# A change to a kernel

A Trainium2 kernel in raw Bass for eight cores. Each change is traced through the code before it is run; then its result is given, and at the end why.

## The inputs

From the reference program:

~~~python
D_MODEL = 1024
BATCH = 2
SEQ = 8192
DEPTH = 1
CHUNK = 64
LEFT_CHUNKS = 8
BAND_CHUNKS = LEFT_CHUNKS + 1
POOL_WIDTH = D_MODEL // 2
POOL_WINDOWS = (2, 4, 8, 16)
N_POOL_GROUPS = len(POOL_WINDOWS)
POOL_GROUP = POOL_WIDTH // N_POOL_GROUPS
N_HEADS = 8
HEAD_DIM = 64
ATTN_WIDTH = N_HEADS * HEAD_DIM
MAX_REL = 64
D_FF = 2816
N_BRANCHES = 2
IN_WIDTH = POOL_WIDTH + 3 * ATTN_WIDTH
EPS = 1e-6
kernel_name = "hybrid_pool_chunkattn_macaron"
def setup_inputs(seed: int = 0) -> dict:
    key = jax.random.key(seed)
    ks = jax.random.split(key, 24)
    L, D = DEPTH, D_MODEL
    gain = lambda k, n: 1.0 + 0.05 * jax.random.normal(k, (L, n), jnp.float32)
    return {
        "x": _normal(ks[0], (BATCH, SEQ, D), 1.0),
        "ffn1_norm": gain(ks[1], D),
        "ffn1_w_gate": _normal(ks[2], (L, D, D_FF), D ** -0.5),
        "ffn1_w_up": _normal(ks[3], (L, D, D_FF), D ** -0.5),
        "ffn1_w_down": _normal(ks[4], (L, D_FF, D), D_FF ** -0.5),
        "mix_norm": gain(ks[5], D),
        "w_in": _normal(ks[6], (L, D, IN_WIDTH), D ** -0.5),
        "pool_w": _normal(ks[7], (L, N_POOL_GROUPS, POOL_GROUP, POOL_GROUP), POOL_GROUP ** -0.5),
        "pool_scale": 1.0 + 0.1 * jax.random.normal(ks[8], (L, POOL_WIDTH), jnp.float32),
        "rel_bias": _normal(ks[9], (L, N_HEADS, 2 * MAX_REL + 1), 0.1),
        "w_branch_pool": _normal(ks[10], (L, POOL_WIDTH, D), POOL_WIDTH ** -0.5),
        "w_branch_attn": _normal(ks[11], (L, ATTN_WIDTH, D), ATTN_WIDTH ** -0.5),
        "w_gate": _normal(ks[12], (L, D, N_BRANCHES * D), D ** -0.5),
        "b_gate": _normal(ks[13], (L, N_BRANCHES * D), 0.02),
        "w_out": _normal(ks[14], (L, D, D), D ** -0.5),
        "ffn2_norm": gain(ks[15], D),
        "ffn2_w_gate": _normal(ks[16], (L, D, D_FF), D ** -0.5),
        "ffn2_w_up": _normal(ks[17], (L, D, D_FF), D ** -0.5),
        "ffn2_w_down": _normal(ks[18], (L, D_FF, D), D_FF ** -0.5),
        "final_norm": 1.0 + 0.05 * jax.random.normal(ks[19], (D,), jnp.float32),
    }
~~~

## The kernel

This version passes the check below. Parts that the changes do not touch are left out, as marked.

~~~python
import contextlib
import itertools
import numpy as np
import concourse.bass as bass
import concourse.mybir as mybir
from concourse.bass_utils import run_bass_kernel_spmd
F32 = mybir.dt.float32
BF16 = mybir.dt.bfloat16
AF = mybir.ActivationFunctionType
ALU = mybir.AluOpType
D = 1024
DFF = 2816
NJ = DFF // 128
# ... lines 14 to 28 left out
def _def_slots():
    for f in (1, 2):
        for jp in range(NJ // 2):
            SLOT_SIZES[f"GU{f}_{jp}"] = 4096
        for m in range(8):
            SLOT_SIZES[f"DN{f}_{m}"] = DFF
    for cq in range(3):
        SLOT_SIZES[f"IN{cq}"] = 4096
    SLOT_SIZES["INV"] = 4096
    SLOT_SIZES["PW"] = 512
# ... lines 39 to 56 left out
def _build_wst(inp):
    wst = np.empty((128, WST_TOT), np.float32)
    def put(name, arr):
        o, n = SLOT_OFF[name]
        assert arr.shape == (128, n), (name, arr.shape, n)
        wst[:, o:o + n] = arr
    for f, pre in ((1, "ffn1"), (2, "ffn2")):
        wg, wu, wd = inp[pre + "_w_gate"][0], inp[pre + "_w_up"][0], inp[pre + "_w_down"][0]
        for jp in range(NJ // 2):
# ... lines 66 to 69 left out
            put(f"GU{f}_{jp}", np.concatenate(parts, axis=1))
        for m in range(8):
            put(f"DN{f}_{m}", _colchunk(wd, m * 128))
    w_in = inp["w_in"][0]
    for cq in range(3):
        put(f"IN{cq}", np.concatenate([_colchunk(w_in, (4 * cq + c) * 128) for c in range(4)], axis=1))
    put("INV", _colchunk(w_in, 1536, 512))
    put("PW", inp["pool_w"][0].transpose(1, 0, 2).reshape(128, 512))
    wgt, wbp, wba = inp["w_gate"][0], inp["w_branch_pool"][0], inp["w_branch_attn"][0]
    for mq in range(2):
        put(f"GA{mq}", np.concatenate([_colchunk(wgt, (4 * mq + c) * 128) for c in range(4)], axis=1))
    for mq in range(4):
# ... lines 82 to 84 left out
        put(f"GB{mq}", np.concatenate(parts, axis=1))
    w_out = inp["w_out"][0]
    for mq in range(2):
        put(f"WO{mq}", np.concatenate([_colchunk(w_out, (4 * mq + c) * 128) for c in range(4)], axis=1))
# ... lines 89 to 94 left out
    cv[:, C_GF:C_GF + 8] = inp["final_norm"].reshape(8, 128).T
    cv[:, C_PS:C_PS + 4] = inp["pool_scale"][0].reshape(4, 128).T
    cv[:, C_BG:C_BG + 16] = inp["b_gate"][0].reshape(16, 128).T
    rb = inp["rel_bias"][0]
    cv[:, C_CB:C_CB + 8] = np.broadcast_to(rb[:, 128][None, :], (128, 8))
    k = np.arange(128)[:, None]
    q = np.arange(128)[None, :]
    bt = np.empty((128, 8, 256), np.float32)
    for t in range(2):
        idx = np.clip(128 * t + q - k, -64, 64) + 64
        bt[:, :, t * 128:(t + 1) * 128] = rb[:, idx].transpose(1, 0, 2)
    return cv, bt.reshape(128, 2048)
def _core_consts(t0):
    msk = np.zeros((128, 256), np.float32)
    msk[64:128, 0:64] = NEG
    invc = np.empty((128, 4, 16), np.float32)
    tpos = t0 + np.arange(16)
    for g, w in enumerate(WINDOWS):
        invc[:, g, :] = (1.0 / np.minimum(tpos + 1, w))[None, :]
    hflag = np.full((128, 64), 1.0 if t0 > 0 else 0.0, np.float32)
    ones = np.ones((128, 64), np.float32)
    return np.concatenate([msk, invc.reshape(128, 64), hflag, ones], axis=1)
class Count:
    def __init__(self, sem, table):
        self.sem, self.table, self.found, self.n = sem, table, {}, 0
    def did(self, *work):
        self.n += 1
        self.found[work] = self.n
        return 1
    def so_far(self, *work):
        self.found[work] = self.n
    def at(self, *work):
        return self.table[work] if self.table else 1
class Turns:
    def __init__(self, n, table):
        self.n, self.table, self.found, self.next, self.owner = n, table, {}, 0, {}
    def take(self, work, emptied):
        i = self.next
        self.next = (i + 1) % self.n
        before = self.owner.get(i)
        self.owner[i] = emptied
        self.found[work] = i
        return i, before
    def put(self, i, work, emptied):
        before = self.owner.get(i)
        self.owner[i] = emptied
        self.found[work] = i
        return before
    def of(self, *work):
        return self.table[work] if self.table else 0
class Lean:
    def __init__(self, eng):
        self.eng, self.top = eng, {}
    def wait_ge(self, sem, value):
        if self.top.get(id(sem), 0) < value:
            self.top[id(sem)] = value
            self.eng.wait_ge(sem, value)
def step(side):
    next(side, None)
def nothing():
    return iter(())
PAIRED = (2, 3, 4)
NHEAD = 2
PASS_F = {0: 1, 1: 1, 2: 2, 3: 1, 4: 2}
PASS_SUBS = {0: (0, 1), 1: (0,), 2: (0, 1), 3: (0, 1), 4: (0, 1)}
PASS_HEAD = {0: 0, 1: 0, 2: 2, 3: 2, 4: 2}
NORM_UP = {0: ("G1H", "G1A1"), 1: ("G1A0",), 2: ("G3A0", "G3A1"), 3: ("G1B0", "G1B1"), 4: ("G3B0", "G3B1")}
NORM_DOWN = {0: ("G2H", "G2A1"), 1: ("G2A0",), 2: ("GFA0", "GFA1"), 3: ("G2B0", "G2B1"), 4: ("GFB0", "GFB1")}
NORM_IN = {"A": ("G2A0", "G2A1"), "B": ("G2B0", "G2B1")}
NORM_OUT = {"A": ("G3A0", "G3A1"), "B": ("G3B0", "G3B1")}
IN_ORDER = {"A": (1, 0), "B": (0, 1)}
SUB0 = {"A": 1, "B": 3}
NEXT_UP = {"A": 2, "B": 4}
def up_order(p):
    head = PASS_HEAD[p]
    if p in PAIRED:
        return [(jp, s) for s in PASS_SUBS[p] for jp in range(NHEAD)] + [(jp, 2) for jp in paired_jps(p)]
    return ([(jp, s) for s in PASS_SUBS[p] for jp in range(head)]
            + [(jp, s) for jp in range(head, NJ // 2) for s in PASS_SUBS[p]])
def down_steps(p):
# ... lines 175 to 187 stand in the diff
GOES_TO = {"m1": (0, 0), "m2": (0, 0), "m6": (0, 1), "m3": (0, 1), "m5": (1, 1), "m7": (1, 1), "m4": (1, 0)}
def last_is_m5(p, n):
    return n == 2 and p != 2
def final_of(p, x):
    if x[0] == "whole":
        return x[1], x[2]
    if x[0] in ("m2", "m3", "m4", "m5" if last_is_m5(p, x[1]) else "m7"):
        m, s = GOES_TO[x[0]]
        return 2 * x[1] + m, s
    return None
def done_order(p, s):
# ... lines 199 to 205 stand in the diff
        return [(m, 0) for m in range(8)]
    return [(m, s) for m in range(5) for s in range(2)] + [(m, s) for s in range(2) for m in range(5, 8)]
def in_order(w):
    a, b = IN_ORDER[w]
    return ([(cq, c, a) for cq in (0, 2) for c in range(4)] + [(cq, c, b) for cq in (0, 2) for c in range(4)]
            + [(cq, c, s) for cq in (3, 1) for s in (a, b) for c in range(4)])
SLOT_LIST = []
def _def_list():
    def up(p):
        SLOT_LIST.extend((p, f"GU{PASS_F[p]}_{jp}") for jp in range(NJ // 2))
    def down(p):
        SLOT_LIST.extend((p, f"DN{PASS_F[p]}_{m}") for m in ((6, 7, 0, 1, 2, 3, 4, 5) if p in PAIRED else range(8)))
    up(0)
    down(0)
    SLOT_LIST.extend(("H", x) for x in ("IN2", "INV", "IN0"))
    for w, p, q in (("A", 1, 2), ("B", 3, 4)):
        up(p)
        down(p)
        SLOT_LIST.extend((w, x) for x in ("IN0", "IN2", "INV", "IN1", "PW", "GA0", "GA1", "GB0", "GB1", "GB2", "GB3",
                                          "WO0", "WO1"))
        up(q)
        down(q)
_def_list()
SLOT_NO = {x: k for k, x in enumerate(SLOT_LIST)}
RING = RING_SLOTS * SLOT_ELEMS
WHOLE_AT = tuple(i * SLOT_ELEMS for i in range(RING_SLOTS))
HEAD_AT = WHOLE_AT[:2]
# ... lines 233 to 240 stand in the diff
def slot_kind(k):
    if k < 0:
        return None
    ph, name = SLOT_LIST[k]
    n = int(name.split("_")[1]) if "_" in name else -1
    if ph in PAIRED:
        if name[:2] == "DN":
            return "down", n
        return ("summed" if n >= NHEAD else "head"), n
    return "plain", n
def is_summed(k):
    kind = slot_kind(k)
    return kind is not None and kind[0] == "summed"
def ring_places():
    at, freed_by, sums_at, sums_freed_by = {}, {}, {}, {}
    held = []
    def put(places, size, rank, event):
        def last(o):
            return max([(-1, 0, None)] + [x for lo, hi, x in held if lo < o + size and o < hi], key=lambda x: x[:2])
        o = min(places, key=lambda o: last(o)[:2])
        before = last(o)[2]
        held.append((o, o + size, (*rank, event)))
        return o, before
    def step_of(p, *names):
        steps = down_steps(p)
# ... lines 266 to 272 stand in the diff
                steps = down_steps(ph)
                rank = (base, max(i for i, x in enumerate(steps) if x[0] == "whole" and x[1] == n)
                        if ph != 4 else len(steps))
# ... lines 276 to 288 stand in the diff
            places = ((8192, 0, 4096)[(n - NHEAD) % 3],)
        elif kind == "head":
            places = HEAD_AT
        elif ph == "B":
            places = (B_AT[name],)
        elif name in ("WO0", "WO1"):
            places = (WHOLE_AT[3 + int(name[-1])],)
        else:
            places = WHOLE_AT
        at[k], freed_by[k] = put(places, SLOT_SIZES[name] if kind == "plain" else SLOT_ELEMS, rank, ("slot", k))
        for x in (k - 1, k):
            if is_summed(x) and x not in sums_at and (x == k - 1 or not is_summed(x - 1)):
                sums_at[x], sums_freed_by[x] = put((SUM_AT[slot_kind(x)[1] % 2],), 3072, (x, 0), ("slot", x))
        if kind == "summed" and n == NJ // 2 - 1:
            sums_at[k], sums_freed_by[k] = put((SUM_AT[n % 2],), 3072, (k, 0), ("slot", k))
    return at, freed_by, sums_at, sums_freed_by
SLOT_AT, SLOT_FREED_BY, SUMS_AT, SUMS_FREED_BY = ring_places()
SLOT_SEM = {k: k % N_RING_SEMS for k in range(len(SLOT_LIST))}
SLOT_NTH = {k: sum(x % N_RING_SEMS == k % N_RING_SEMS for x in range(2, k + 1)) for k in range(len(SLOT_LIST))}
UNITS = [([(-1, 0, 4)], (0, 128, 128), True),
         ([(0, 0, 4)], (0, 256, 0), False),
         ([(1, 1, 3), (-4, 0, 1)], (0, 256, 0), True),
         ([(2, 2, 2), (-3, 0, 2)], (0, 256, 0), True),
         ([(3, 3, 1), (-2, 0, 3)], (0, 128, 0), True)]
ATT_UNITS = [(s, p, u) for s in range(2) for p in range(4) for u in range(5)]
N_UNITS = len(ATT_UNITS)
def build_nc(tables):
    nc = bass.Bass("TRN2", target_bir_lowering=False)
    xT = nc.dram_tensor("xT", [D, TLOC], F32, kind="ExternalInput").ap()
    wst = nc.dram_tensor("wst", [128, WST_TOT], F32, kind="ExternalInput").ap()
    cvd = nc.dram_tensor("cv", [128, C_TOT], F32, kind="ExternalInput").ap()
    btd = nc.dram_tensor("bt", [128, 2048], F32, kind="ExternalInput").ap()
    ccd = nc.dram_tensor("cc", [128, 448], F32, kind="ExternalInput").ap()
    outT = nc.dram_tensor("outT", [D, OWN], F32, kind="ExternalOutput").ap()
    xTv = xT.rearrange("(c p) t -> p c t", p=128)
    outv = outT.rearrange("(c p) t -> p c t", p=128)
    es = contextlib.ExitStack()
    with es:
        def sb(name, shape, dt):
            return es.enter_context(nc.sbuf_tensor(name, shape, dt))
        def semaphore(name):
            return es.enter_context(nc.semaphore(f"s_{name}"))
        xs = sb("xs", [128, 8, 1024], F32)
        hs = sb("hs", [128, 8, 1024], BF16)
        AREG = 28800
        areg = sb("areg", [128, AREG], BF16)
        ring = sb("ring", [128, RING], BF16)
        Kt = sb("Kt", [128, 4, KT_BLOCKS * 128], BF16)
        Vt = sb("Vt", [128, KT_BLOCKS, VROW], BF16)
        biasT = sb("biasT", [128, 8, 256], F32)
        cvt = sb("cvt", [128, C_TOT], F32)
        epst = sb("epst", [128, 2], F32)
        cct = sb("cct", [128, 448], F32)
        rtmp = sb("rtmp", [128, 1024], F32)
        ones_bf = sb("ones_bf", [128, 128], BF16)
        ucarry = sb("ucarry", [128, 4, 16], F32)
        tmp16 = sb("tmp16", [128, 16], F32)
        NTMP = 5
        ftmp = sb("ftmp", [128, NTMP + 1, 512], F32)
        NSQ = 3
        sqt = sb("sqt", [128, NSQ, 512], BF16)
        Pt = sb("Pt", [128, 2, 1024], BF16)
        ps = es.enter_context(nc.psum_tensor("ps", [128, 4096], F32))
        pscr = ftmp[:].rearrange("p a b -> p (a b)")[:, 0:2080].rearrange("p (k t) -> p k t", k=2)
        mskt = cct[:, 0:256]
        invct = cct[:, 256:320].rearrange("p (g t) -> p g t", g=4)
        hflagt = cct[:, 320:384]
        ones64 = cct[:, 384:448]
        ASUB = NJ * 512
        up32 = areg[:, 0:8320].bitcast(F32).rearrange("p (g t) -> p g t", g=4)
        MX = areg[:, 8320:12416].rearrange("p (c t) -> p c t", c=4)
        YP = MX
        Q = areg[:, 12416:16512].rearrange("p (c t) -> p c t", c=4)
        vw = areg[:, 12416:16512].bitcast(F32).rearrange("p (k t) -> p k t", k=4)
        ATT = areg[:, 16512:20608].rearrange("p (c t) -> p c t", c=4)
        XP_OFF = 2 * ASUB
        xp_main = areg[:, XP_OFF:XP_OFF + 6144].bitcast(F32).rearrange("p (c t) -> p c t", c=6)
        xp_p = Pt[:, 0, :].bitcast(F32)
        xp_f = ftmp[:, NTMP, :]
        HH_OFF = 14 * 512
# ... lines 369 to 401 left out
        def sums_read(event):
            ph, name = SLOT_LIST[event[1]]
            n = int(name[4:]) // 2
            return s_dve, DV.at("d4", ph, n)
# ... lines 406 to 616 left out
        def tensor_engine(t):
# ... lines 618 to 623 left out
            def weights(ph, name):
                k = SLOT_NO[ph, name]
# ... lines 626 to 718 left out
            def paired(p, jp, side):
# ... lines 720 to 733 left out
                def m1(w):
                    by = (DV, ("a", p, j2, 0)) if w else (AC, ("silu", p, j2, 0))
                    emptied(BANK.put(w, ("chain", p, jp, w), by))
                    product(w, a[:, 0, w, 0], rows(n0, 0, 0), True).then_inc(s_mm, MM.did("m1", p, jp, w))
                def m2(w):
                    b = next(thirds)
                    by = (DV, ("a", p, j1, 0)) if w else (DV, ("c11", p, jp, 0))
                    emptied(BANK.put(b, ("second", p, jp, w), by))
                    product(b, a[:, 0, w, 1], rows(n0, 4, 0), True).then_inc(s_mm, MM.did("m2", p, jp, w))
                def m6(w):
# ... lines 744 to 746 left out
                    product(w, sm[:, 1, w], lambda c: th[:, 1, c], False).then_inc(s_mm, MM.did("m6", p, jp, w))
                def m5(w):
                    b = next(thirds)
                    by = (DV, ("a", p, j1, 1)) if w else (DV, ("c12", p, jp, 0))
                    emptied(BANK.put(b, ("fifth", p, jp, w), by))
                    q.wait_ge(s_dve, DV.at("th", p, 0))
                    q.wait_ge(s_gps, GP.at("s1", k))
                    product(b, sm[:, 0, w], lambda c: th[:, 0, c], True).then_inc(s_mm, MM.did("m5", p, jp, w))
                def m7(w):
# ... lines 756 to 758 left out
                    product(w, a[:, 1, w, 0], lambda c: hs[:, c, 512:1024], False).then_inc(s_mm, MM.did("m7", p, jp, w))
                def m4(w):
                    q.wait_ge(s_dve, DV.at("c22", p, jp, w))
                    q.wait_ge(s_dve, DV.at("th", p, 2))
                    product(w, a[:, 1, w, 1], lambda c: th[:, 2, c], False).then_inc(s_mm, MM.did("m4", p, jp, w))
                def m3(w):
# ... lines 765 to 767 left out
                    product(b, sm[:, 2, w], rows(n1, 4, 1), False).then_inc(s_mm, MM.did("m3", p, jp, w))
                m1(0)
                m1(1)
                m2(0)
                m6(0)
                step(side)
                m2(1)
                m6(1)
                m5(0)
                m7(0)
                step(side)
                m5(1)
                m7(1)
                m4(0)
                step(side)
                m3(0)
                m4(1)
                m3(1)
# ... lines 786 to 788 left out
            def up(p, side, after={}):
                for jp, s in up_order(p):
# ... lines 791 to 795 left out
                    ph = f"GU{PASS_F[p]}_{jp}"
                    nid = NORM_UP[p][s]
                    cols = slice(s * 512, (s + 1) * 512)
                    for jj in range(2):
                        j = 2 * jp + jj
                        gate_by = (DV, ("t", p, j, s)) if p == 0 else (AC, ("silu", p, j, s))
                        for which, by in (("gate", gate_by), ("up", (DV, ("a", p, j, s)))):
# ... lines 803 to 805 left out
                            k = SLOT_NO[p, ph]
                            if k == 1:
                                q.wait_ge(s_part[1][min(base // 1024, 2)], 16)
                            else:
                                weights(p, ph)
# ... lines 811 to 815 left out
                        MM.so_far("slot", SLOT_NO[p, ph])
# ... lines 817 to 840 left out
            def half_product(p, kind, n):
# ... lines 842 to 844 left out
                low, high = (lambda k: slot_ap(k, 0, HALF_C)), (lambda k: slot_ap(k, HALF_C, DFF))
                apart = n == 2
                w, rows, first, last = {
                    "m1": (low(k1), lambda i: a_ap(i, 0), True, False),
                    "m2": (high(k1), lambda i: a_ap(HALF_J + i, 0), True, True),
                    "m6": (down_sum_ap(p, n, 1), lambda i: half_tile(p, 1, i), False, False),
                    "m5": (down_sum_ap(p, n, 0), lambda i: half_tile(p, 0, i), True, False),
                    "m7": (low(k2), lambda i: half_tile(p, 2, i), False, apart),
                    "m3": (high(k1), lambda i: a_ap(HALF_J + i, 1), False, True),
                    "m4": (high(k2), lambda i: half_tile(p, 3, i), apart, True)}[kind]
                if kind == "m1":
                    done = (DV, ("u3", p, n)) if apart else (DV, ("x", p, 2 * n + 1, 0))
                    b = CHAIN_BANK["a", n]
                    before = BANK.put(b, ("a", p, n), done)
                    emptied(before)
                if kind == "m2":
                    b = CHAIN_BANK["b", n]
                    before = BANK.put(b, ("b", p, n), (DV, ("x", p, 2 * n, 0)))
                    emptied(before)
                if kind == "m5":
                    b = CHAIN_BANK["c", n]
                    before = BANK.put(b, ("c", p, n), (DV, ("x", p, 2 * n, 1)))
                    emptied(before)
                    q.wait_ge(count, by.at("d1", p, n))
                if kind == "m6":
                    q.wait_ge(s_dve, DV.at("part", "m1", p, n))
                    q.wait_ge(count, by.at("d2", p, n))
                if kind == "m7":
                    q.wait_ge(s_dve, DV.at("part", "m6", p, n))
                    q.wait_ge(count, by.at("d3", p, n))
                if kind == "m3":
                    q.wait_ge(s_dve, DV.at("x", p, 5, 1) if last_is_m5(p, n) else DV.at("part", "m5", p, n))
                    q.wait_ge(count, by.at("d4", p, n))
                if kind == "m4":
                    weights(p, f"DN{PASS_F[p]}_{2 * n + 1}")
                    if apart:
                        b = CHAIN_BANK["d", n]
                        before = BANK.put(b, ("d", p, n), (DV, ("x", p, 2 * n + 1, 0)))
# ... lines 883 to 885 left out
                if kind in ("m6", "m7") or (kind == "m4" and not apart):
                    b = CHAIN_BANK["a", n]
                if kind == "m3":
                    b = CHAIN_BANK["c", n]
                half = {"m6": 1, "m5": 0, "m7": 2, "m4": 3}.get(kind)
                for i in range(HALF_J):
                    if half is not None:
                        q.wait_ge(s_dve, DV.at("half", p, half, i))
                    elif kind == "m1":
                        q.wait_ge(s_dve, DV.at("a", p, i, 0))
                    else:
                        q.wait_ge(s_dve, DV.at("a", p, HALF_J + i, 0 if kind == "m2" else 1))
# ... lines 898 to 900 left out
                MM.so_far(*(("slot", k1) if kind in ("m1", "m2", "m3") else
                            ("slot", k2) if kind in ("m7", "m4") else ("sums", k2)))
            def paired_down(p, side):
                BANK.next = 1 if p == 2 else 3
                for x in down_steps(p):
                    if x[0] == "whole":
                        down_group(p, x[1], x[2], nothing, side)
                    else:
                        if x == ("m3", 2) and p == 3:
# ... lines 910 to 913 left out
            def last_down():
# ... lines 915 to 923 left out
                steps = down_steps(4)
                BANK.next = 3
                for g, x in enumerate(steps):
                    done = final_of(4, steps[g - 2]) if g >= 2 else None
                    if done is not None and done[1] == 1:
                        quarter_sums(done[0])
                    if x == ("m3", 2):
# ... lines 931 to 936 left out
                late = [final_of(4, x)[0] for x in steps[-2:]]
# ... lines 938 to 956 left out
            def halo_in():
                k = weights("H", "IN2")
# ... lines 959 to 969 left out
                k = weights("H", "INV")
# ... lines 971 to 976 left out
                k = weights("H", "IN0")
# ... lines 978 to 985 left out
            def w_in(w):
                for n, (cq, c, s) in enumerate(in_order(w)):
# ... lines 988 to 990 left out
                    k = weights(w, "INV" if cq == 3 else f"IN{cq}")
# ... lines 992 to 1005 left out
            def attention(w):
# ... lines 1007 to 1070 left out
                def pool_products():
                    for g in range(4):
                        for s in range(2):
                            k = weights(w, "PW")
# ... lines 1075 to 1166 left out
        def scalar_engine(e):
# ... lines 1168 to 1176 left out
            def square_summed(src, nid, kc):
                if nid == "G1B0":
                    square(src, nid, kc, (MM, ("sum", nid, kc)))
                elif nid == "G1B1":
                    q.wait_ge(s_mm, MM.at("m3", 2, NJ // 2 - 1, 1))
# ... lines 1182 to 1230 left out
            def paired(p, jp, side):
# ... lines 1232 to 1241 left out
                kept("t1", 0, 0, "m1", (DV, ("a", p, j1, 0)))
                kept("t1", 1, 1, "m1", (DV, ("c11", p, jp, 1)))
                step(side)
                kept("t2", 0, 0, "m6", (DV, ("a", p, j1, 1)))
                silu_of("t1", j1, 0, "c11")
                kept("t2", 1, 1, "m6", (DV, ("c12", p, jp, 1)))
                step(side)
                kept("t3", 0, BANK.of("fifth", p, jp, 0), "m5", (DV, ("a", p, j2, 1)))
                kept("t3", 1, BANK.of("fifth", p, jp, 1), "m5", (DV, ("c22", p, jp, 1)))
# ... lines 1251 to 1254 left out
                q.wait_ge(s_mm, MM.at("m4", p, jp, 0))
# ... lines 1256 to 1291 left out
            def paired_down(p, side):
                for x in down_steps(p):
                    if x == ("m3", 2) and p != 2:
# ... lines 1295 to 1442 left out
        def vector_engine(e):
# ... lines 1444 to 1548 left out
            def paired(p, jp, side):
# ... lines 1550 to 1557 left out
                def product(n, j, s, b, c):
                    q.wait_ge(s_act, AC.at("silu", p, j, s))
                    if c is None:
                        q.wait_ge(s_mm, MM.at("m4", p, jp, 1))
# ... lines 1562 to 1566 left out
                joined("c11", "t1", 0, t_ap("t1", 0), second(0), "m2")
                joined("c11", "t1", 1, bank_ap(second(1)), second(1), "m2")
                step(side)
                product("t1", j1, 0, second(1), "c11")
                joined("c22", "t3", 0, t_ap("t3", 0), 0, "m7")
                step(side)
                joined("c22", "t3", 1, bank_ap(5), 1, "m7")
                product("t3", j2, 1, 5, "c22")
                joined("c12", "t2", 0, t_ap("t2", 0), fifth(0), "m3")
                step(side)
                product("t4", j2, 0, 1, None)
                joined("c12", "t2", 1, bank_ap(fifth(1)), fifth(1), "m3")
# ... lines 1579 to 1603 left out
                    q.wait_ge(s_x[s], X_AGAIN[p, s])
                if p == 0:
                    if m:
                        q.wait_ge(s_dve, DV.at("x", 0, m - 1, s))
                    e.scalar_tensor_tensor(out=ftmp[:, s, :], in0=bank_ap(BANK.of("dn", 0, m, s)), scalar=0.5,
                                           in1=scale_ap(NORM_UP[0][s]), op0=ALU.mult,
                                           op1=ALU.mult).then_inc(s_dve, DV.did("y", m, s))
                    q.wait_ge(s_act, AC.at("sq", NORM_UP[0][s], 7))
                    q.wait_ge(s_dve, DV.at("y", m, s))
                    e.tensor_tensor(out=xs_ap(m, s), in0=ftmp[:, s, :], in1=xs_ap(m, s),
                                    op=ALU.add).then_inc(s_dve, DV.did("x", 0, m, s))
                    return
                e.scalar_tensor_tensor(out=xs_ap(m, s), in0=bank_ap(BANK.of("dn", p, m, s)), scalar=0.5, in1=xs_ap(m, s),
                                       op0=ALU.mult, op1=ALU.add).then_inc(s_dve, DV.did("x", p, m, s))
            def down(p, side, first_half):
                order = down_order(p)
                for g, (m, s) in enumerate(order):
                    if g:
                        pm, psub = order[g - 1]
                        if 1 <= pm <= 6:
                            add(NORM_DOWN[p][psub], pm)
                        if (pm, psub) == (7, 0):
                            side = first_half
                    step(side)
                    evict(p, m, s)
                    step(side)
            def half_diff(p, n, ii):
                for i in ii:
                    for j, s in (((i, 0), (i, 1)), ((HALF_J + i, 1),), ((i, 1), (HALF_J + i, 1)),
                                 ((HALF_J + i, 0),))[n]:
                        q.wait_ge(s_dve, DV.at("a", p, j, s))
                    if n in (1, 2):
                        q.wait_ge(s_dve, DV.at("half", p, 0, i))
                    if n == 3:
                        q.wait_ge(s_dve, DV.at("half", p, 1, i))
                    if n == 2 and p == 2:
                        q.wait_ge(s_mm, MM.at("dn", p, 7, 1))
                    in0, in1 = ((a_ap(i, 1), a_ap(i, 0)), (a_ap(HALF_J + i, 1), half_tile(p, 0, i)),
                                (a_ap(HALF_J + i, 1), a_ap(i, 1)), (a_ap(HALF_J + i, 0), half_tile(p, 1, i)))[n]
                    e.tensor_tensor(out=half_tile(p, n, i), in0=in0, in1=in1,
                                    op=ALU.subtract).then_inc(s_dve, DV.did("half", p, n, i))
            def weight_sum(p, n, i):
                k1, k2 = down_slots(p, n)
                for k in (k1, k2):
                    q.wait_ge(s_ring[SLOT_SEM[k]], 16 * SLOT_NTH[k])
                low1, high1 = slot_ap(k1, 0, HALF_C), slot_ap(k1, HALF_C, DFF)
                low2, high2 = slot_ap(k2, 0, HALF_C), slot_ap(k2, HALF_C, DFF)
                s1, s2 = down_sum_ap(p, n, 0), down_sum_ap(p, n, 1)
                if i == 1:
                    q.wait_ge(s_mm, MM.at(*SUMS_FREED_BY[k2]))
                    if SUMS_FREED_BY[k2][0] == "sums":
                        q.wait_ge(*sums_read(SUMS_FREED_BY[k2]))
                    e.tensor_tensor(out=s1, in0=low2, in1=high2, op=ALU.add).then_inc(s_dve, DV.did("d1", p, n))
                if i == 2:
                    q.wait_ge(s_dve, DV.at("d1", p, n))
                    e.tensor_tensor(out=s2, in0=s1, in1=low1, op=ALU.subtract).then_inc(s_dve, DV.did("d2", p, n))
                if i == 3:
                    q.wait_ge(s_dve, DV.at("d1", p, n))
                    e.tensor_tensor(out=low2, in0=low1, in1=low2, op=ALU.subtract).then_inc(s_dve, DV.did("d3", p, n))
                if i == 4:
                    q.wait_ge(s_dve, DV.at("d2", p, n))
                    q.wait_ge(s_mm, MM.at("m2", p, n))
                    e.tensor_tensor(out=high1, in0=high1, in1=s2, op=ALU.subtract).then_inc(s_dve, DV.did("d4", p, n))
            def between(p, x):
                if p == 2:
                    if x == ("whole", 6, 0):
                        half_diff(2, 3, range(6))
                    if x == ("whole", 6, 1):
                        half_diff(2, 3, range(6, HALF_J))
                        weight_sum(2, 0, 3)
                    if x == ("whole", 7, 1):
                        half_diff(2, 2, range(5))
                    if x == ("m1", 0):
                        half_diff(2, 2, range(5, HALF_J))
                else:
                    if x == ("whole", 7, 0):
                        half_diff(p, 2, range(6))
                    if x == ("m1", 0):
                        half_diff(p, 2, range(6, HALF_J))
                    if x == ("m2", 0):
# ... lines 1684 to 1689 stand in the diff
                    weight_sum(p, 1, 1)
                    weight_sum(p, 1, 2)
# ... lines 1692 to 1703 stand in the diff
                    q.wait_ge(s_x[s], X_AGAIN[p, s])
                e.scalar_tensor_tensor(out=xs_ap(m, s), in0=bank_ap(b), scalar=0.5, in1=xs_ap(m, s),
                                       op0=ALU.mult, op1=ALU.add).then_inc(s_dve, DV.did(*work))
# ... lines 1707 to 1713 stand in the diff
                    step(side)
                    while len(pending) > 0:
                        add(*pending.pop())
                    if x[0] == "whole":
                        evict(p, x[1], x[2])
                        step(side)
                    else:
                        kind, n = x
                        b = CHAIN_BANK[{"m2": "b", "m5": "c", "m3": "c"}.get(kind, "d" if x == ("m4", 2) else "a"), n]
                        q.wait_ge(s_mm, MM.at(kind, p, n))
                        if kind == "m2":
                            q.wait_ge(s_dve, DV.at("part", "m1", p, n))
                        if kind == "m7":
                            if not last_is_m5(p, n):
                                q.wait_ge(s_dve, DV.at("part", "m5", p, n))
                        if kind == "m5":
                            if last_is_m5(p, n):
                                q.wait_ge(s_dve, DV.at("part", "m7", p, n))
                        if kind == "m3":
                            q.wait_ge(s_dve, DV.at("part", "m6", p, n))
                        if x == ("m4", 2):
                            q.wait_ge(s_dve, DV.at("u3", p, n))
                        m, s = GOES_TO[kind]
                        gather(p, 2 * n + m, s, b,
                               ("part", kind, p, n) if final_of(p, x) is None else ("x", p, 2 * n + m, s))
                        if x == ("m7", 2):
                            gather(p, 2 * n + 1, 0, b, ("u3", p, n))
                    between(p, x)
                    if final_of(p, x) is not None:
                        m, s = final_of(p, x)
                        c = done_order(p, s).index(m)
                        if 1 <= c <= 6 and not (p == 4 and s == 1):
                            pending.append((NORM_DOWN[p][s], c))
                while len(pending) > 0:
                    add(*pending.pop())
            def last_down(first_half):
                paired_down(4, nothing())
                def evict_quarter(qr, m):
                    t0 = 512 + qr * 256
                    q.wait_ge(s_mm, MM.at("dnq", qr, m))
                    e.scalar_tensor_tensor(out=xs[:, m, t0:t0 + 256], in0=bank_ap(BANK.of("dnq", qr, m), 256), scalar=0.5,
                                           in1=xs[:, m, t0:t0 + 256], op0=ALU.mult,
                                           op1=ALU.add).then_inc(s_dve, DV.did("xq", qr, m))
                def apply_quarter(qr, k0):
                    t0 = 512 + qr * 256
                    q.wait_ge(s_act, AC.at("rq", qr))
                    for kc in (k0, k0 + 1):
                        e.scalar_tensor_tensor(out=xs[:, kc, t0:t0 + 256], in0=xs[:, kc, t0:t0 + 256],
                                               scalar=cvt[:, C_GF + kc:C_GF + kc + 1], in1=bank_ap(6 + qr, 256),
                                               op0=ALU.mult, op1=ALU.mult).then_inc(s_dve, DV.did("hq", qr, kc))
                step(first_half)
                evict_quarter(0, 6)
                step(first_half)
                step(first_half)
                evict_quarter(0, 7)
                step(first_half)
                evict_quarter(1, 6)
                apply_quarter(0, 0)
                evict_quarter(1, 7)
                for k0 in (2, 4, 6):
                    apply_quarter(0, k0)
                for k0 in (0, 2, 4, 6):
                    apply_quarter(1, k0)
            def pooling(w):
                L = 16 + 1024
                def wait_rows(g):
                    for s in range(2):
                        q.wait_ge(s_act, AC.at("u", w, g, s))
                if w == "A":
                    q.wait_ge(s_act, AC.at("uh"))
                else:
                    q.wait_ge(s_dve, DV.at("carry", "A"))
                e.tensor_copy(out=up32[:, :, 0:16], in_=ucarry[:]).then_inc(s_dve, DV.did("pre", w))
                yield
                for g, win in enumerate(WINDOWS):
                    wait_rows(g)
                    q.wait_ge(s_dve, DV.at("pre", w))
                    if g:
                        q.wait_ge(s_dve, DV.at("mx", w, g - 1))
                    rows, v, k, st = up32[:, g, :], 0, 0, 1
# ... lines 1794 to 1983 left out
~~~

## The check

Each version is built for the chip and then run in the instruction-level simulator with its race detector on. The run must end, and the outputs must be finite and agree with the reference within bounds. A version can fail by a data race, a semaphore race, a deadlock, NaN or inf, wrong values, a read of memory that it has not written, or a refusal by the build. The simulator fills memory that was never written with NaN and refuses most reads of bytes that still belong to an earlier tile.

## Change 1, to the kernel above

~~~diff
--- before.py
+++ after.py
@@ -175,13 +175,15 @@
     first = ((6, 0), (6, 1), (7, 0), (7, 1)) if p == 2 else ((6, 0), (7, 0))
     steps = [("whole", m, s) for m, s in first]
     steps += [("m1", 0), ("m2", 0), ("m1", 1), ("m2", 1)]
+    if p != 2:
+        steps += [("m1", 2), ("m2", 2)]
     steps += [(x, 0) for x in ("m6", "m5", "m7", "m3", "m4")]
     if p == 2:
         steps += [(x, 1) for x in ("m6", "m5", "m7", "m3", "m4")]
         steps += [(x, 2) for x in ("m1", "m2", "m6", "m5", "m7", "m4", "m3")]
     else:
         steps += [(x, 1) for x in ("m6", "m5", "m7")]
-        steps += [("m1", 2), ("m2", 2), ("m6", 2), ("m4", 1), ("m7", 2), ("m4", 2), ("m5", 2), ("m3", 1), ("m3", 2)]
+        steps += [("m6", 2), ("m4", 1), ("m7", 2), ("m4", 2), ("m5", 2), ("m3", 1), ("m3", 2)]
     if p == 3:
         steps += [("whole", 6, 1), ("whole", 7, 1)]
     return steps
@@ -199,7 +201,7 @@
     return [final_of(p, x)[0] for x in down_steps(p) if final_of(p, x) is not None and final_of(p, x)[1] == s]
 HALF_J = NJ // 2
 HALF_C = HALF_J * 128
-CHAIN_BANK = {("a", 0): 0, ("b", 0): 1, ("a", 1): 2, ("b", 1): 3, ("c", 0): 4, ("c", 1): 1, ("a", 2): 0, ("b", 2): 3,
+CHAIN_BANK = {("a", 0): 0, ("b", 0): 1, ("a", 1): 2, ("b", 1): 3, ("c", 0): 4, ("c", 1): 0, ("a", 2): 1, ("b", 2): 3,
               ("c", 2): 4, ("d", 2): 3}
 def down_order(p):
     if len(PASS_SUBS[p]) == 1:
@@ -233,8 +235,8 @@
 SUM_AT = (14336, 17408)
 UNIT_AT = (17408, 14336, 11264, 8448, 5632, 2816, 0)
 AHEAD_AT = {"DN6": RING, "DN7": RING + DFF}
-B_AT = {"IN0": 8448, "IN2": 12544, "INV": 0, "IN1": 4096, "PW": 16640, "GA0": 8192, "GA1": 12288, "GB0": 0, "GB1": 4096,
-        "GB2": 16384, "GB3": 8192, "WO0": 12288, "WO1": 16384}
+B_AT = {"IN0": 11264, "IN2": 15360, "INV": 0, "IN1": 4096, "PW": 8192, "GA0": 11264, "GA1": 15360, "GB0": 0, "GB1": 4096,
+        "GB2": 8192, "GB3": 4096, "WO0": 16384, "WO1": 12288}
 N_RING_SEMS = 10
 def paired_jps(p):
     return range(NHEAD, NJ // 2) if p in PAIRED else range(0)
@@ -266,7 +268,7 @@
         return max(i for i, x in enumerate(steps) if x in names)
     for k, (ph, name) in enumerate(SLOT_LIST):
         kind, n = slot_kind(k)
-        rank = (k, 0)
+        rank = (k + 2, 1) if name == "PW" else (k, 0)
         if kind == "down":
             base = SLOT_NO[ph, name[:4] + "6"]
             if n >= 6:
@@ -276,13 +278,13 @@
                 places = UNIT_AT if ph == 2 else (AHEAD_AT[f"DN{n}"],)
             else:
                 rank = (base, step_of(ph, ("m4", n // 2)) if n % 2 else step_of(ph, ("m3", n // 2)))
-                places = UNIT_AT[:4] if ph == 2 and n == 5 else UNIT_AT
+                places = (UNIT_AT[:4] if ph == 2 else (0,)) if n == 5 else UNIT_AT
             at[k], freed_by[k] = put(places, DFF, rank, ("slot", k))
             pair = {2: 0, 4: 1, 5: 2}.get(n)
             if pair is not None:
                 x = SLOT_NO[ph, f"{name[:4]}{2 * pair + 1}"]
                 rank = (base, max(step_of(ph, ("m5", pair)), step_of(ph, ("m6", pair))))
-                sums_at[x], sums_freed_by[x] = put(UNIT_AT if n < 5 else UNIT_AT[:4] if ph == 2 else UNIT_AT[4:], DFF,
+                sums_at[x], sums_freed_by[x] = put(UNIT_AT if n < 5 else UNIT_AT[:4] if ph == 2 else (8448,), DFF,
                                                      rank, ("sums", x))
             continue
         if kind == "summed":
@@ -1684,6 +1686,7 @@
                         half_diff(p, 3, range(6))
                     if x == ("m1", 1):
                         half_diff(p, 3, range(6, HALF_J))
+                        weight_sum(p, 0, 3)
                 if x == ("m2", 1):
                     weight_sum(p, 0, 4)
                 if x == ("m5", 0):
@@ -1692,12 +1695,12 @@
                 if x == ("m7", 0):
                     weight_sum(p, 1, 3)
                     weight_sum(p, 1, 4)
-                if x == (("m3", 1) if p == 2 else ("m7", 1)):
+                if x == (("m3", 1) if p == 2 else ("m5", 1)):
                     weight_sum(p, 2, 1)
                     weight_sum(p, 2, 2)
-                if x == (("m4", 1) if p == 2 else ("m1", 2)):
+                if x == (("m4", 1) if p == 2 else ("m6", 2)):
                     weight_sum(p, 2, 3)
-                if x == ("m2", 2):
+                if x == (("m2", 2) if p == 2 else ("m4", 1)):
                     weight_sum(p, 2, 4)
             def gather(p, m, s, b, work):
                 if (p, s) in X_AGAIN:
@@ -1707,7 +1710,7 @@
             def paired_down(p, side):
                 half_diff(p, 0, range(HALF_J))
                 half_diff(p, 1, range(HALF_J))
-                for i in (1, 2) if p == 2 else (1, 2, 3):
+                for i in (1, 2):
                     weight_sum(p, 0, i)
                 pending = []
                 for x in down_steps(p):
~~~

### Trace

1. Hunks in order.
- `down_steps`, p 3 and 4: m1 and m2 of pair 2 move in front of `("m6", 0)`.
- `CHAIN_BANK`: c1 goes 1 to 0, a2 goes 0 to 1, for every paired pass.
- `B_AT`: new ring offsets for phase B.
- `ring_places`: PW rank becomes `(k + 2, 1)`; for p 3 and 4, DN5 is fixed at 0 and the pair 2 sums at 8448.
- Vector `between` and `paired_down`: `weight_sum(p, 0, 3)` moves after m1 1, and the pair 2 sums follow m5 1, m6 2 and m4 1.

2. Step list for p=3: whole 6, whole 7, m1 0, m2 0, m1 1, m2 1, m1 2, m2 2, m6 0, m5 0, m7 0, m3 0, m4 0, m6 1, m5 1, m7 1, m6 2, m4 1, m7 2, m4 2, m5 2, m3 1, m3 2, whole 6 and 7 of sub 1. For p=4 the last two are absent. The PE and vector loops shown both run over this list.

3. Banks, first trips. a0=0, b0=1, a1=2, b1=3. Then m1 2 takes bank 1, whose owner is `("b", 0)` with release `("x", p, 0, 0)`, the vector read of m2 0. `emptied(before)` is given that release. m2 2 takes bank 3, released by `("x", p, 2, 0)`. Neither release needs a later PE step.

4. Banks, middle and last trips. Does m5 1 in bank 0 destroy chain a0? That chain holds partial sums until m4 0, and its recorded release is `("x", p, 1, 0)`, the read after m4 0. In the list m4 0 precedes m5 1. m6 1 and m7 1 stay in bank 2, m6 2 and m7 2 in bank 1. m4 2 takes bank 3 after `("x", p, 4, 0)`, and m5 2 takes bank 4 after `("x", p, 0, 1)`. m3 1 continues bank 0 and m3 2 bank 4. No `first_mm` falls in a bank with a chain open. The Trainium skill's PSUM page says such a clear covers the whole bank in the written quadrants, so this separation is needed, and it holds.

5. Same table for p=2, whose order is unchanged. m5 1 enters bank 0 after m4 0, and m1 2 enters bank 1 after m2 0's read. In p=3 the trailing whole groups go through the same owner table. Bank 1's recorded release is `u3`, gathered after m7 2's own gather. The bank change closes.

6. Ring for p=3. The last summed slots are 8 at 8192, 9 at 0, 10 at 4096; their sums end at 14336 (10) and 17408 (9). Taking the smallest rank each time gives DN0 11264, DN1 8448, DN2 17408, pair 0 sums 0, DN3 14336, DN4 5632, pair 1 sums 2816. DN5 at 0 follows the pair 0 sums. Pair 2 sums at 8448 follow DN1.

7. Can the early m1 2 starve? It reads low(DN4), and DN4's place is freed by up slot 10. DN0 to DN3, ahead of it in the list, are freed by up slots too. No down product is in that chain. Its activations `("a", p, i, 0)` are from the up pass. The weight wait at lines 842-844 is left out; m4 separately calls `weights` for the odd slot.

8. DN5 is needed by `weight_sum(p, 2, 1)` after the vector's m5 1. Its place is freed by the pair 0 sums, last read by PE at m5 0 and by vector d4 of pair 0, issued after m2 1. `sums_read` names that d4. The loader using it is left out, but the event kind is an old one. Both releases come well before m5 1, so there is no cycle.

9. d1 and d2 of pair 2 write 8448..11264, DN1's old bytes. `q.wait_ge(s_mm, MM.at(*SUMS_FREED_BY[k2]))` waits for DN1's slot, whose last mark is m4 0. Vector reads of DN1 end with d3, which m7 0 waited for, and m7 precedes m4. Ordered.

10. Vector placement against PE. PE m6 2 needs d2 of pair 2, made after vector m5 1, which needs only MM m5 1. m7 2 needs d3, made after m6 2. m3 2 needs d4, made after m4 1, with `MM.at("m2", p, 2)` long past. m7 0 needs d3 of pair 0, made after m1 1, and d1 is behind its own wait. No loop. d3 overwrites low2 only after d1, and m4 reads untouched high2.

11. Phase B over p=3. The allocator keeps only the highest rank among overlaps, so ranks must follow real release order. IN0 11264..15360 overlaps DN0 (m3 0) and DN3 (m4 1): waits m4 1. IN2 15360..19456 overlaps DN3 and DN2 (m3 1): waits m3 1. INV 0..4096 overlaps DN5 (m4 2) and pair 1 s1 (m5 1): waits m4 2. IN1 4096..8192 overlaps pair 1 sums and DN4: waits m3 2, behind m3 1, which waited d4 of pair 1. PW 8192..8704 overlaps DN4 and pair 2 sums: waits m3 2. All correct.

12. Within B. GA0 follows IN0, GA1 follows IN2, GB0 follows INV, GB1 follows IN1, GB3 follows GB1. WO0 16384..20480 follows GA1. WO1 12288..16384 overlaps GA0 and GA1, taking GA1. GB2 8192..12288 overlaps PW and GA0's last 1024 elements. With the new rank it waits only for PW. Is GA0 finished by then? `rank = (k + 2, 1)` places PW's last use after GA1's; the order of `pool_products` against the GA products is left out. The printed lines do not contradict it.

13. Phase A. Slot 41 starts at place 1, so PW sits at place 0. GB2 now follows GA0 at place 1 and GB3 follows GA1 at place 2. WO0 and WO1 follow GB0 and GB1. In p=2, head 0 follows PW, head 1 follows GB2, summed 2 follows GB3. One aligned occupant each, so no lost event.

14. Semaphores are shared by slots ten apart. INV shares with p=3's DN6, and can load before whole 6 of sub 1. PE already waited for DN6 at whole 6 of sub 0; a repeat wait through `Lean` is dropped, its value being no higher. PW shares with DN0, waited before m3 2. Closed.

15. `done_order(p, 0)` becomes 6, 7, 0, 2, 4, 1, 3, 5, derived from the same steps for the vector adds. The sub 1 order is unchanged, as are `steps[-2:]` in `last_down`. m1 2 running earlier only reads activations sooner.

16. No fault follows from the printed lines. The riskiest new access is GB2's load over GA0's tail, resting on the PW rank; next is m5 1 in bank 0, closed by release `("x", p, 1, 0)`. Should the rank be wrong, the failure would be a data race. The forecast is a pass.

Verdict before the run: it passes the check (chance of passing: 80 in 100).

### Result

The version passed the check. It also gave the right result on a Trainium2 chip.

## Why change 1 passed

A near version failed with a data race:

~~~text
RaceCondition: Single-core race (core 0)
WRITE(ring) without proper synchronization with prior op READ(ring) which is PE instruction #5658, but this WRITE is only synchronized with PE instructions through #5645. The current op is SDMA packets on SWDGE queue 0 (qPoolDynamic) engines 0,1,2,3,4,5,6,7,8,9,10,11,12,13,14,15 (#114 on engine 0).
Prior Instruction I-7308 :  PE Matmult out=[dt.float32@ps_set+3584:[[4096, 64], [1, 512]]] in=[dt.bfloat16@areg_set+9856:[[28800, 128], [1, 512]], dt.bfloat16@ring_set+8320:[[20480, 128], [1, 64]]] start_tensor_calc=True stop_tensor_calc=True tile_size=(128, 64) tile_position=(0, 0) 
[cut]
~~~

From that version to this one:

~~~diff
--- before.py
+++ after.py
@@ -269,5 +269,5 @@
     for k, (ph, name) in enumerate(SLOT_LIST):
         kind, n = slot_kind(k)
-        rank = (k, 0)
+        rank = (k + 2, 1) if name == "PW" else (k, 0)
         if kind == "down":
             base = SLOT_NO[ph, name[:4] + "6"]
~~~

`put` keeps one predecessor per load: `before = last(o)[2]`, the highest-ranked of all overlapping occupants. In phase B, GB2 (8192 to 12288) overlaps both PW (8192 to 8704) and GA0 (11264 to 15360). The rule from the code is that this single event must be the reader that finishes last, because the other gets no separate wait.

PW stands just before GA0 in the slot list. Under the near version's `rank = (k, 0)`, with k PW's number, GA0 ranks (k+1, 0) and wins, so GB2's DMA waits for GA0 and leaves PW uncovered. The message fits: the unsynchronized PE read is 64 columns of the ring at 8320, which is 8192 + 128, group 1 of PW. Its other operand, areg 9856, is MX at group 1, second 512 columns. That is a pool product, PE #5658, while the write was ordered only through #5645. The cut message does not name the writer, but in the printed slot list and `B_AT` GB2 is the next load after PW that covers 8320.

`rank = (k + 2, 1) if name == "PW" else (k, 0)` puts PW above GA0 and GA1, so GB2 waits for PW's last product. PE matmuls complete in program order, by the Trainium skill's TensorE page, so GA0's earlier reads are then covered too. That GA0's reads come earlier rests on left-out lines; the clean run agrees.

The trace in hindsight. The forecast was right. Step 12 decided it: it found GB2 over both PW and GA0 and tied safety to the new rank. Step 12 is false in one detail: "GA0's last 1024 elements". The overlap is 11264 to 12288, the first 1024 of GA0; step 16 repeats it as "GA0's tail".

Step 12 left open the order of `pool_products` against the GA products, a left-out region. The passing run, with the near version's late PW read, settles that PW's event covers GA0. Step 7 left the m1 weight wait open and step 8 the loader's use of `sums_read`; the pass reports no deadlock or race at either. The bank and step-order counts recount correctly.

To carry over. When ring offsets change so that one load overlaps two earlier slots, and the allocator keeps only the highest-ranked predecessor, check that the rank follows the order of last reads and not the order of loading.
